# A change to a kernel

A Trainium2 kernel in raw Bass. Each change is traced through the code before it is run; then its result is given, and at the end why.

## The inputs

From the reference program:

~~~python
D_MODEL = 1024
BATCH = 1
SEQ = 512
DEPTH = 1
HEAD_DIM = 64
N_META = 16
BLOCK_Q = 128
PAD = BLOCK_Q - N_META
SEG_BLOCKS = 8
SUB = 64
RWKV_HEADS = 6
SB_HEADS = 5
FOX_HEADS = 5
RWKV_W = RWKV_HEADS * HEAD_DIM
SB_W = SB_HEADS * HEAD_DIM
FOX_W = FOX_HEADS * HEAD_DIM
DECAY_RANK = 64
ICLR_RANK = 64
N_BRANCH = 3
SHIFT_W = 3 * RWKV_W + DECAY_RANK + ICLR_RANK
REST_W = 3 * SB_W + 3 * FOX_W + FOX_HEADS + N_BRANCH * D_MODEL
D_IN = SHIFT_W + REST_W
N_GROUPS = 4
EXPERTS_PER_GROUP = 4
N_EXPERTS = N_GROUPS * EXPERTS_PER_GROUP
TOP_K = 2
D_EXPERT = 256
NORM_EPS = 1e-6
RWKV_LN_EPS = 64e-5
NEG_INF = -1e30
kernel_name = "hybrid_rwkv7_stickbreak_fox_hiermoe"
~~~

The reference program's inputs, by name, type and shape:

~~~text
x: float32 [1, 512, 1024]
meta_tokens: float32 [16, 1024]
norm1_g: float32 [1, 1024]
w_in: float32 [1, 1024, 6277]
rwkv_mu: float32 [1, 1280]
rwkv_w_up: float32 [1, 64, 384]
rwkv_w0: float32 [1, 384]
rwkv_a_up: float32 [1, 64, 384]
rwkv_a0: float32 [1, 384]
rwkv_k_k: float32 [1, 6, 64]
rwkv_k_a: float32 [1, 6, 64]
rwkv_r_k: float32 [1, 6, 64]
rwkv_ln_g: float32 [1, 384]
rwkv_ln_b: float32 [1, 384]
fox_f_b: float32 [1, 5]
fox_q_g: float32 [1, 64]
fox_k_g: float32 [1, 64]
w_p_rwkv: float32 [1, 384, 1024]
w_p_sb: float32 [1, 320, 1024]
w_p_fox: float32 [1, 320, 1024]
w_out: float32 [1, 1024, 1024]
norm2_g: float32 [1, 1024]
moe_wg: float32 [1, 1024, 4]
moe_bg: float32 [1, 4]
moe_we: float32 [1, 1024, 16]
moe_be: float32 [1, 16]
moe_w_gate: float32 [1, 16, 1024, 256]
moe_w_up: float32 [1, 16, 1024, 256]
moe_w_down: float32 [1, 16, 256, 1024]
~~~

## The kernel

This version passes the check below. Parts that the changes do not touch are left out, as marked.

~~~python
from contextlib import ExitStack
import concourse.bass as bass
from concourse import mybir
F32 = mybir.dt.float32
U32 = mybir.dt.uint32
I32 = mybir.dt.int32
ALU = mybir.AluOpType
ACT = mybir.ActivationFunctionType
AX = mybir.AxisListType.X
P = 128
D = 1024
DC = D // P
META = 16
SEQ = 512
L = META + SEQ
HALF = L // 2
NT = SEQ // P
HD = 64
RH, SH, FH = 6, 5, 5
RW, SW, FW = RH * HD, SH * HD, FH * HD
RC = RW // P
SHIFT_W = 3 * RW + 2 * HD
SC = SHIFT_W // P
# ... lines 24 to 30 left out
C_G = C_F + FH
PIECE = 256
RING = 3
# ... lines 34 to 41 stand in the diff
EPS = 1e-6
LN_EPS = 64e-5
DECAY = 0.6065306597126334
NEG = -1e30
EARLY_GATES = 5
# ... lines 47 to 55 stand in the diff
NOV = SEQ * 2 // (CAP + 1)
N_SUM = NR - 3
MAIN = [EPG * (r % 3) + r // 3 for r in range(NR)]
# ... lines 59 to 69 left out
PLAN = weight_slots()
# ... lines 71 to 80 left out
FOX_N = [META + P * (i + 1) for i in range(NT)]
# ... lines 82 to 86 left out
def hybrid_layer(nc, x, meta, g1, w_in, mu, w_up, w0, a_up, a0, k_k, k_a, r_k, ln_g, ln_b, f_b, q_g, k_g,
                 wp_r, wp_s, wp_f, w_out, g2, wg, bg, we, be, m_gate, m_up, m_down, out):
    n2_dram = nc.dram_tensor("n2_rows", [SEQ, D], F32, kind="Internal").ap()
    f_dram = nc.dram_tensor("forget_rows", [FH, L], F32, kind="Internal").ap()
    with ExitStack() as ctx:
        def sb(name, shape, dt=F32):
            return ctx.enter_context(nc.sbuf_tensor(name, shape, dt))
        sems = {}
        def sem(name):
            if name not in sems:
                sems[name] = ctx.enter_context(nc.semaphore(name))
            return sems[name]
        ctx.enter_context(nc.allow_non_contiguous_dma("small parameter vectors"))
        ps = ctx.enter_context(nc.psum_tensor("ps", [P, 8, 512], F32))
        psf = ps[:].rearrange("p b n -> p (b n)")
# ... lines 102 to 116 stand in the diff
        reset = sb("reset", [P, L])
        chan = sb("chan", [P, 64])
        g1c, muc, w0c, a0c = chan[:, 0:8], chan[:, 8:18], chan[:, 18:21], chan[:, 21:24]
# ... lines 120 to 134 left out
        f_min = sb("f_min", [P, 4])
        f_sum = sb("f_sum", [P, 4])
        f_inv = sb("f_inv", [P, 2])
# ... lines 138 to 144 stand in the diff
            if start is not None:
                at[0] = start
            n = 1
            for s in shape:
                n *= s
            v = arena[:, at[0]:at[0] + n]
            at[0] += n
            assert at[0] <= ARENA, at[0]
            if len(shape) == 2:
                v = v.rearrange("p (a b) -> p a b", a=shape[0])
            if len(shape) == 3:
                v = v.rearrange("p (a b c) -> p a b c", a=shape[0], b=shape[1])
            return v
        U = carve([SC, L + 1])
        QK = carve([10, L])
        QKV_flat = arena[:, SC * (L + 1):]
        V = carve([5, 2 * SW])
# ... lines 162 to 187 stand in the diff
        fcum = carve([L])
        s_a = carve([2, 2 * SEQ])
        carve([64])
# ... lines 191 to 230 left out
        w1 = [halves(part(after_wpr, W1N)), halves(yT_all[:].rearrange("p a b -> p (a b)")[:, 0:W1N]), halves(w1_c),
              halves(part(base, W1N)), halves(part(xs_at, W1N))]
        rows2 = lambda o: [part(o, D), part(o + D, D)]
        w2 = [rows2(0), rows2(W2N), [part(after_wpr + W1N, D), w2_c1], rows2(base + W1N), rows2(xs_at + W1N)]
# ... lines 235 to 270 left out
        for i, (_, cols) in enumerate(pieces):
# ... lines 272 to 277 left out
        def slot_sem(i):
            return sem(f"ring{i % RING}" if i < N_HOME else f"late{i - N_HOME}")
        groups = [(N_SHIFT + f // 4, "q", f // 2, f % 2) for f in range(20)] + [(N_SHIFT + 5 + f // 4, "v", f // 4, f % 4) for f in range(8)]
        groups += [(N_SHIFT + 6, "tail", 0, 4)]
        NF = len(groups)
# ... lines 283 to 296 stand in the diff
        issued, filled = {}, HEAD_FILL
        for key, n_ in pe_order:
            issued[key] = filled
            filled += n_
# ... lines 301 to 314 left out
            def done(ins, s=chain):
                count[s] = count.get(s, 0) + 1
                ins.then_inc(sem(s), 1)
                eng.wait_ge(sem(s), count[s])
            return done
        @block.sync
        def _(sp):
            sp.dma_start(h[:, 0, :], x[0:P, :]).then_inc(sem("tile_in0"), 16)
            sp.dma_start(metax[0:META, :], meta).then_inc(sem("meta_in"), 16)
# ... lines 324 to 326 left out
            def load_piece(i):
                col = 0
                for c0, n in pieces[i][1]:
                    sp.dma_start(slot(i)[:, :, col:col + n], wv[:, :, c0:c0 + n]).then_inc(slot_sem(i), 16)
# ... lines 331 to 333 left out
            for dst, src in ((muc, mu.rearrange("(c p) -> p c", p=P)),
# ... lines 335 to 339 left out
                sp.dma_start(dst, src).then_inc(par, 16)
# ... lines 341 to 344 left out
            for dst, src in ((lgc, ln_g.rearrange("(c p) -> p c", p=P)), (lbc, ln_b.rearrange("(c p) -> p c", p=P)),
# ... lines 346 to 353 left out
                sp.dma_start(dst, src).then_inc(par, 16)
            for i in range(RING, len(pieces)):
                if i < N_SHIFT + 3:
                    sp.wait_ge(sem("chunk_psum"), 2 * (i - RING + 1))
# ... lines 358 to 364 left out
            def gate_weights(n):
# ... lines 366 to 369 left out
                c0 = C_G + (n % 3) * D + (n // 3) * P
                sp.dma_start(weights_of_gate(n), wv[:, :, c0:c0 + P]).then_inc(sem(f"tile_in{n % 4}"), 16)
# ... lines 372 to 380 left out
            for dc in range(DC):
# ... lines 382 to 385 left out
                s = sem(f"late{dc % 2}")
                cs = slice(dc * P, dc * P + P)
                sp.dma_start(wpr[dc % 2][:, 0:3, :], wp_r[:, cs].rearrange("(c p) n -> p c n", p=P)).then_inc(s, 16)
                for b, w in ((1, wp_s), (2, wp_f)):
                    sp.dma_start(wpr[dc % 2][:, 3 * b:3 * b + 2, :], w[0:256, cs].rearrange("(c p) n -> p c n", p=P)).then_inc(s, 16)
                    lo = 64 * (b - 1)
                    sp.dma_start(wpr[dc % 2][lo:lo + 64, 3 * b + 2, :], w[256:320, cs]).then_inc(s, 16)
# ... lines 393 to 401 left out
            def expert_in(i):
                e, s, _ = PLAN[i]
                sp.dma_start(w1[s][:, 0, :, :], m_gate[e, :, :].rearrange("(p c) n -> p c n", c=DC)).then_inc(sem(f"moe_w{s}"), 16)
                sp.dma_start(w1[s][:, 1, :, :], m_up[e, :, :].rearrange("(p c) n -> p c n", c=DC)).then_inc(sem(f"moe_w{s}"), 16)
            def expert_out(i):
                e, s, _ = PLAN[i]
                for c in range(2):
                    sp.dma_start(w2[s][c], m_down[e, c * P:(c + 1) * P, :]).then_inc(sem(f"moe_d{s}"), 16)
# ... lines 410 to 441 left out
            with sp.Fori(0, NOV) as k:
                with sp.If(k < n_ov):
                    e = sp.value_load(ovi[0:1, bass.ds(k + 1, 1)], min_val=0, max_val=NE - 1)
                    sp.wait_ge(sem("down_psum"), k + NR)
                    for half, src in ((0, m_gate), (1, m_up)):
                        sp.dma_start(w1[0][:, half, :, :], src[bass.ds(e, 1), :, :].rearrange("e (p c) n -> p (e c) n", c=DC)).then_inc(sem("moe_w0"), 16)
# ... lines 448 to 456 left out
        def _(pool):
            done = follow(pool, "pool_chain")
            g = nc.gpsimd
            def masked(ap, fill_in, op, pattern, base_, mult, fill=0.0):
                done(g.memset(ap, fill_in))
                done(g.affine_select(out=ap, in_=ap, pattern=pattern, compare_op=op, fill=fill, base=base_,
                                     channel_multiplier=mult))
            done(g.memset(ident[:], 1.0))
            done(g.affine_select(out=ident[:], in_=ident[:], pattern=[[1, P]], compare_op=ALU.is_equal, fill=0.0, base=0,
# ... lines 466 to 476 stand in the diff
            for i in range(2):
# ... lines 478 to 487 stand in the diff
                for i in range(2):
                    q = slice(64 * i, 64 * i + 64)
                    a = mask_tmp[q, lv, :].rearrange("p (b w) -> p b w", b=nb)
                    done(g.memset(a, 1.0))
                    done(g.affine_select(out=a, in_=a, pattern=[[-2 * m, nb], [0, 2 * m]], compare_op=ALU.is_ge, fill=0.0, base=-m, channel_multiplier=1))
# ... lines 493 to 513 left out
            for m in range(6):
# ... lines 515 to 517 left out
                g.tensor_tensor(z, z, norm_rs[m % 2][q, :], ALU.mult).then_inc(sem("fnorm_done"), 1)
# ... lines 519 to 526 left out
            for i in range(NT):
                src = f_dram[:, 0:FOX_N[i]].rearrange("(a h) n -> a h n", a=1).broadcast_to([P, FH, FOX_N[i]])
                g.dma_start(fbias[:, :, FOX_AT[i]:FOX_AT[i + 1]], src).then_inc(sem("f_rows"), 16)
            pool.wait_ge(sem("f_rows"), 16 * (NT + 1))
            for i in range(NT):
                d = fbias[:, :, FOX_AT[i + 1] - P:FOX_AT[i + 1]]
                g.affine_select(out=d, in_=d, pattern=[[0, FH], [-1, P]], compare_op=ALU.is_ge, fill=NEG, base=0,
                                channel_multiplier=1).then_inc(sem("consts_ready"), 1)
# ... lines 535 to 548 left out
            def final_rows(col, s):
                g.indirect_dma_start(out=out[:, :], out_offset=bass.IndirectOffsetOnAxis(ap=dest[:, col:col + 1], axis=0),
                                     in_=yo[s], in_offset=None, bounds_check=SEQ - 1, oob_is_err=False).then_inc(sem(f"y_out{s}"), 16)
            def rows_back(col, s):
                g.indirect_dma_start(out=out[:, :], out_offset=bass.IndirectOffsetOnAxis(ap=dest[:, col:col + 1], axis=0),
                                     in_=yo[s], in_offset=None, bounds_check=SEQ - 1, oob_is_err=False, compute_op=ALU.add).then_inc(sem(f"y_out{s}"), 16)
# ... lines 555 to 598 left out
        def _(act):
# ... lines 600 to 629 left out
            def group_out():
                f = out_n[0]
                out_n[0] += 1
                _, kind, j, i = groups[f]
                act.wait_ge(sem("fill_psum"), f + 1)
                b = group_bank(f)
                if kind == "q":
                    dst = QK[:, j, i * HALF:(i + 1) * HALF]
# ... lines 638 to 652 left out
            def groups_out(key):
                while out_n[0] < NF and (DC * (out_n[0] + 1) if out_n[0] < NF - 1 else STEPS) <= issued[key]:
                    group_out()
# ... lines 656 to 665 left out
            for n, j in enumerate(chunk_at):
# ... lines 667 to 677 left out
                if n == 6:
                    log_norm(2)
                    log_exp_tables()
                    for c in range(RC):
                        done(a.activation(Kt[:, c, 0:L], Kt[:, c, 0:L], ACT.Exp, scale=-0.5), "rs_ready")
# ... lines 683 to 719 stand in the diff
                            if c >= 1:
                                act.wait_ge(sem("norm_psum"), c)
                            done(a.activation(tmp_shift[:, 0, :], QK[:, 4 + c, :], ACT.Square), "fsq_ready")
# ... lines 723 to 771 left out
            for u, (gi, i) in enumerate(FOX_UNITS):
                if len(FOX_GROUPS[gi]) == 2:
# ... lines 774 to 776 left out
                    a.activation(pT[:, u % 2, 1, 0:i + 1, :], ps[:, 3 * (u % 2) + 1, 0:(i + 1) * P].rearrange("p (k n) -> p k n", n=P), ACT.Copy).then_inc(sem("pTs_ready"), 1)
# ... lines 778 to 809 left out
            def hidden_T(t, s, slot_free):
# ... lines 811 to 813 left out
                a.activation(hT[:, s, :, :].rearrange("p c n -> p (c n)"), ps[:, 3, 0:2 * P], ACT.Copy).then_inc(sem("hT_ready"), 1)
            def silu(t, s, bank, slot_free):
# ... lines 816 to 818 left out
                a.activation(hg[:, s, 0:DE], ps[:, bank, 0:DE], ACT.Silu).then_inc(sem("silu_ready"), 1)
            def y_low(t, s, col, stores):
# ... lines 821 to 823 left out
                a.activation(yo[s][:, 0:512], ps[:, 4, :], ACT.Copy, scale=coef[:, col:col + 1]).then_inc(sem("y_low"), 1)
# ... lines 825 to 840 left out
        def _(dve):
            v = nc.vector
            done = follow(dve, "dve_chain")
            ts, tt, stt = v.tensor_scalar, v.tensor_tensor, v.scalar_tensor_tensor
# ... lines 845 to 856 left out
            for t in range(NT):
# ... lines 858 to 867 left out
                if t == 1:
                    dve.wait_ge(sem("xT_psum"), 2)
# ... lines 870 to 879 stand in the diff
                j = chunk_at[n]
                dve.wait_ge(sem("chunk_out"), n + 1)
                d_ = tmp_shift[:, 1, :]
                done(tt(d_, U[:, j, 0:L], U[:, j, 1:L + 1], ALU.subtract))
                done(stt(U[:, j, 1:L + 1], d_, muc[:, j:j + 1], U[:, j, 1:L + 1], ALU.mult, ALU.add), *s_)
# ... lines 885 to 895 left out
            dve.wait_ge(sem("consts_ready"), 1)
# ... lines 897 to 908 left out
            done(tt(BL, AL, tb[:], ALU.mult))
            for c in range(RC):
                done(ts(tb[:, c, :], tb[:, c, :], 1.0, kac[:, c:c + 1], ALU.subtract, ALU.mult))
                done(stt(KL[:, c, :], tb[:, c, :], 1.0, k_[:, c, :], ALU.add, ALU.mult))
                done(stt(tb[:, c, :], r_[:, c, :], rkc[:, c:c + 1], KL[:, c, :], ALU.mult, ALU.mult), "head_in")
# ... lines 914 to 927 stand in the diff
            done(v.memset(stat[:, 13:14], 0.0), "dve_phase")
            for c in range(RC):
# ... lines 930 to 932 left out
            done(v.tensor_copy(tc_[:], tb[:]), "bonus_moved")
            def gate_logits(n):
                dve.wait_ge(sem("gate_psum"), n + 1)
                done(v.tensor_copy(gate(n), ps[:, gate_bank(n), :]), "gate_out")
            dve.wait_ge(sem("g1_in"), PARAMS_B)
# ... lines 938 to 967 stand in the diff
            dve.wait_ge(sem("fill_out"), NF)
            done(tt(flog[:, 0:4, :], flog[:, 0:4, :], fb[:].rearrange("p (a n) -> p a n", a=1).broadcast_to([P, 4, FH]), ALU.add))
# ... lines 970 to 1034 left out
            dve.wait_ge(sem("consts_ready"), NT + 2)
# ... lines 1036 to 1049 left out
            for u, (gi, i) in enumerate(FOX_UNITS):
# ... lines 1051 to 1068 left out
                lo = 64 if nh == 1 else 0
# ... lines 1070 to 1075 left out
            for dc in range(DC):
                for b in range(3):
                    dve.wait_ge(sem("gate_ready"), n + 1)
                    dve.wait_ge(sem("proj_psum"), n + 1)
                    dst = merged[:, dc, :] if b == 0 else macc[:]
# ... lines 1081 to 1141 left out
            c1, c2 = c12[:, 0:NT], c12[:, NT:]
# ... lines 1143 to 1161 left out
            def rows_T(t, s, slot_free):
                for k in range(2):
# ... lines 1164 to 1166 left out
                    v.tensor_tensor(xgT[:, s, 4 * k:4 * k + 4, :], ps[:, k, :].rearrange("p (c n) -> p c n", c=4),
                                    g2p[:, 4 * k:4 * k + 4].rearrange("p (c a) -> p c a", a=1).broadcast_to([P, 4, P]), ALU.mult).then_inc(sem("xgT_ready"), 1)
            def gated(t, s, bank):
                dve.wait_ge(sem("silu_ready"), t + 1)
                v.tensor_tensor(hg[:, s, 0:DE], hg[:, s, 0:DE], ps[:, bank, DE:], ALU.mult).then_inc(sem("hg_ready"), 1)
# ... lines 1172 to 1176 left out
            def y_final(t, s, ss, col):
                for k, landed_, s_ in ((0, "down_low", "y_low"), (1, "down_psum", "y_high")):
                    dve.wait_ge(sem(landed_), t + 1)
                    cols = slice(512 * k, 512 * k + 512)
                    stt(yo[s][:, cols], ps[:, 4 + k, :], coef[:, col:col + 1], so_far[:, ss, cols], ALU.mult, ALU.add).then_inc(sem(s_), 1)
# ... lines 1182 to 1219 left out
            with dve.Fori(0, NOV) as k:
                with dve.If(k < n_ov):
# ... lines 1222 to 1235 left out
                    v.tensor_scalar(tok, d1, SEQ + 0.5, -float(SEQ), ALU.is_gt, ALU.mult).then_inc(sem("ov_step"), 1)
# ... lines 1237 to 1247 left out
        def _(pe):
            mm = nc.tensor.matmul
            tr = nc.tensor.transpose
# ... lines 1251 to 1299 left out
            def head_sums(k):
# ... lines 1301 to 1305 left out
                src = Bt if k < RC else tb
# ... lines 1307 to 1310 left out
            for i in range(N_SHIFT):
                if i >= 1:
                    pe.wait_ge(slot_sem(i), landed[i])
                for j in range(2):
# ... lines 1315 to 1320 left out
                    if n == 5:
                        pe.wait_ge(sem("consts_ready"), 1)
# ... lines 1323 to 1353 left out
            def fill_qkv(count):
                for _ in range(count):
                    next(qkv_steps, None)
# ... lines 1357 to 1367 left out
            def fill(count):
                for _ in range(count):
                    next(gate_steps, None)
            fill_qkv(4 * DC)
            for k in range(RC, 2 * RC):
                head_sums(k)
                fill_qkv(DC)
            fill_qkv(HEAD_FILL - 7 * DC)
            pe.wait_ge(sem("act_phase"), 1)
            pe.wait_ge(sem("dve_phase"), 1)
            pe.wait_ge(sem("head_out"), 2 * RC)
# ... lines 1379 to 1450 stand in the diff
                    if c >= 2:
# ... lines 1452 to 1458 stand in the diff
                        for q in quads:
                            mm(ps[q, 6, 128:128 + CH], KtT[q, c, :], VT[q, c, :], start=True, stop=False)
                            ins = mm(ps[q, 6, 128:128 + CH], BtT[q, c, :], Usb[q, :], start=False, stop=True)
                        ins.then_inc(sem("s_psum"), 1)
                    for q in quads:
# ... lines 1464 to 1468 left out
                    if p == 1 and 1 <= c <= 6:
                        pe.wait_ge(sem("fsq_ready"), c)
                        if c >= 2:
                            pe.wait_ge(sem("fms_ready"), c - 1)
                        for hf in range(2):
                            ins = mm(ps[:, hf, 0:HALF], head_ones[:], tmp_shift[:, 0, hf * HALF:(hf + 1) * HALF], start=True, stop=True)
                        ins.then_inc(sem("norm_psum"), 1)
            pe.wait_ge(sem("y_out_rwkv"), NCH * RC)
            fill(2)
            pe.wait_ge(sem("act_phase"), 2)
            for c in range(RC):
                if c >= 1:
                    pe.wait_ge(sem("ln_used"), c)
                for q, z in enumerate((yT[0], Rt)):
                    mm(ps[:, q, :], head_ones[:], z[:, c, 0:SEQ], start=True, stop=True).then_inc(sem("ln_psum"), 1)
                fill((5, DC)[c] if c < 2 else 0)
# ... lines 1485 to 1490 left out
            for gi, grp in enumerate(SB_GROUPS):
                nh, room = len(grp), SB_FILL[gi]
                for i in (2, 3, 4, 1, 0) if gi == 0 else (1, 2, 3, 4, 0):
# ... lines 1494 to 1500 left out
                    for j, hh in enumerate(grp):
                        cq, bq = qchunk("sb", hh, 0)
                        ck, _ = qchunk("sb", hh, 1)
# ... lines 1504 to 1533 left out
            def scores(u):
# ... lines 1535 to 1543 left out
                for j, k0, k1 in parts[0:len(parts) if len(grp) == 2 else len(parts) // 2]:
                    hh = grp[j]
                    cq, bq = qchunk("fox", hh, 0)
                    ck, _ = qchunk("fox", hh, 1)
# ... lines 1548 to 1557 left out
            for u, (gi, i) in enumerate(FOX_UNITS):
# ... lines 1559 to 1571 left out
                pe.wait_ge(sem("pTs_ready"), sum(len(FOX_GROUPS[g_]) for g_, _ in FOX_UNITS[:u + 1]))
# ... lines 1573 to 1581 left out
            for dc in range(DC):
                pe.wait_ge(sem(f"late{dc % 2}"), LATE_IN + 16 * 5 * (dc // 2 + 1))
                bank = lambda b: (0, 1, 2, 3, 4, 5)[(n + b) % 6]
# ... lines 1585 to 1749 left out
def kernel(**inputs):
# ... lines 1751 to 1756 left out
    for name in _INS:
# ... lines 1758 to 1761 left out
        args.append(nc.dram_tensor("in_" + name, a.shape, _mybir.dt.from_np(a.dtype), kind="ExternalInput").ap())
# ... lines 1763 to 1766 left out
~~~

## The check

Each version is built for the chip and then run in the instruction-level simulator with its race detector on. The run must end, and the outputs must be finite and agree with the reference within bounds. A version can fail by a data race, a semaphore race, a deadlock, NaN or inf, wrong values, a read of memory that it has not written, or a refusal by the build. The simulator fills memory that was never written with NaN and refuses most reads of bytes that still belong to an earlier tile. The race detector takes semaphore waits and drains, with what follows from them, as order. Queue order serves between TensorE's matmuls and transposes, except in the row-tile case below; on another engine it does not order a compute instruction's write after an earlier compute instruction's read, whatever the distance. It also counts as data races, when nothing orders them, two engines on one PSUM bank and 32-partition quadrant, reads included; two matmuls from different row tiles of one tiling mode into one bank and quadrant; and two Pool instructions in which different Q7 cores both read or both write the same 16 partitions, the cores being counted from each operand's start partition. A wait on an engine's compute instruction covers its earlier compute instructions. Most reads of SBUF or PSUM bytes last written under another tensor's name are refused, padding included.

## Change 1, to the kernel above

~~~diff
--- before.py
+++ after.py
@@ -34,8 +34,10 @@
 WARM = (27, 3, 9)
 RING_W = FW + FH
 CH = 64
-NCH = -(-L // CH)
+NCH = SEQ // CH
 LP = NCH * CH
+DECAY_W = META + 1 + NCH * (CH + 1)
+POOL_BUFS = 4 * 3 + 4
 NG, EPG = 4, 4
 NE = NG * EPG
 DE = 256
@@ -47,9 +49,10 @@
 EARLY_SLOTS = 3
 SHIFT_ORDER = (4, 1, 2, 0, 3)
 PARAMS_A, PARAMS_B = 16 * 8, 16 * 14
-INIT_FILL = 9
+META_FILL = (("gram", 3), ("H1", 1), ("G1", 2), ("H2", 1), ("G2", 2), ("H3", 1), ("G3", 2), ("U", 2), ("S", 0))
 TURN_FILL = 5
 LEVEL_FILL = 3
+W_FILL = 4
 CAP = 96
 NR = NE * CAP // P
 T_SPLIT = 4
@@ -102,15 +105,11 @@
         ident = sb("ident", [P, P])
         ones = sb("ones", [P, P])
         head_ones = sb("head_ones", [P, P])
-        tri_le = sb("tri_le", [P, P])
         tri_lt = sb("tri_lt", [P, P])
         tri_sb = sb("tri_sb", [P, P])
-        neg_sb = sb("neg_sb", [P, P])
-        neg_fox = sb("neg_fox", [P, P])
         neg_ones = sb("neg_ones", [P, P])
         ident2 = sb("ident2", [P, CH])
         strict_st = sb("strict_st", [P, CH])
-        strict_ts = sb("strict_ts", [P, CH])
         incl_st = sb("incl_st", [P, CH])
         lev_ts = sb("lev_ts", [P, 6, CH], U32)
         lev_st = sb("lev_st", [P, 6, CH], U32)
@@ -138,7 +137,7 @@
         h = sb("h", [P, NT, D])
         yT_all = sb("yT_all", [P, 9, SEQ])
         yT = [yT_all[:, 3 * i:3 * i + 3, :] for i in range(3)]
-        ARENA = 40700
+        ARENA = 41100
         arena = sb("arena", [P, ARENA])
         at = [0]
         def carve(shape, dt=F32, start=None):
@@ -162,26 +161,35 @@
         flog = carve([5, FH])
         nT = carve([DC, L])
         base = at[0]
-        At = carve([RC, LP], start=base)
-        Rt, Bt, Kt = carve([RC, LP]), carve([RC, LP]), carve([RC, LP])
-        Pc = carve([RC, NCH * (CH + 1)])
+        At = carve([RC, L], start=base)
+        Rt, Bt, Kt = carve([RC, L]), carve([RC, L]), carve([RC, L])
+        Pc = carve([RC, DECAY_W])
         tc_ = carve([RC, L])
+        ta_at = at[0]
         ta = carve([RC, L])
         tb = carve([RC, L])
         un_at = at[0]
-        un = [carve([NCH, CH]) for _ in range(12)]
-        AtT, BtT, KtT, VT, NTm, Nm, AKT, RBT, RKT, Tm, TTm, Hm = un
-        W1T = carve([NCH, CH])
-        W2 = carve([NCH, CH])
-        Ssb = carve([CH])
+        un = [carve([NCH, CH]) for _ in range(POOL_BUFS)]
+        RKTs, RBTs, NTs, Ts = ([un[4 * p + i] for p in range(RC)] for i in range(4))
+        W1Ts, W2s = NTs, Ts
+        AtT, AKT, TTm, Hm = un[4 * RC:]
+        body = lambda z, p: z[:, p, META:L].rearrange("p (n t) -> p n t", t=CH)
+        S0 = carve([RC, CH])
         Usb = carve([CH])
         tmp_shift = carve([2, L])
-        ring = carve([RING, DC * RING_W], start=un_at)
-        assert at[0] <= un_at + 14 * NCH * CH
+        m_at = [un_at + 8 * LP]
+        def meta_buf(w):
+            m_at[0] += RC * w
+            assert m_at[0] <= un_at + 12 * LP
+            return arena[:, m_at[0] - RC * w:m_at[0]].rearrange("p (a n) -> p a n", a=RC)
+        mNT, mT, mTT, mH, mAKT = (meta_buf(META) for _ in range(5))
+        mBT, mKT, mVT, mAKV, mU = (meta_buf(CH) for _ in range(5))
+        ring = carve([RING, DC * PIECE], start=un_at)
+        assert at[0] <= un_at + POOL_BUFS * LP
         xs = carve([NT, D], start=base)
         metax = carve([D])
-        late = [arena[:, 0:DC * RING_W], arena[:, base + 4 * RC * LP + RC * NCH * (CH + 1) + RC * L:][:, 0:DC * RING_W]]
-        norm_rs = [tmp_shift[:, 1, :], arena[:, base + 4 * RC * LP + RC * NCH * (CH + 1) + RC * L + DC * RING_W:][:, 0:L]]
+        late = [arena[:, 0:DC * RING_W], arena[:, ta_at:ta_at + DC * RING_W]]
+        norm_rs = [tmp_shift[:, 1, :], arena[:, ta_at + DC * RING_W:ta_at + DC * RING_W + L]]
         assert DC * RING_W + L <= 2 * RC * L
         mask_tmp = yT[0][:, 0, 0:6 * CH].rearrange("p (a b) -> p a b", a=6)
         fbias = carve([FH, FOX_AT[NT]], start=base)
@@ -283,14 +291,12 @@
         STEPS = (NF + 1) * DC
         last_group = lambda i: max(f for f in range(NF) if groups[f][0] == i)
         scan_fill = lambda p, c: (2, 0 if 1 <= c <= 6 else 4 if c == NCH - 1 else 2, 0)[p]
-        pe_order = []
+        pe_order = [(("meta", k_), n_) for k_, n_ in META_FILL]
         for p_ in range(RC):
-            for k_ in range(4):
-                pe_order.append((("tr", p_, k_), TURN_FILL if k_ == 3 else 0))
-            pe_order.append((("init", p_), INIT_FILL))
+            pe_order.append((("turn", p_), TURN_FILL))
             for lv_ in range(1, 6):
                 pe_order.append((("H", p_, lv_), 2 + LEVEL_FILL))
-            pe_order += [(("w1", p_), 0), (("akv", p_), 2), (("w2", p_), 3)]
+            pe_order.append((("w", p_), W_FILL))
             pe_order += [(("y", p_, c_), scan_fill(p_, c_)) for c_ in range(NCH)]
         last_fill = [k_ for k_, _ in pe_order].index(("H", RC - 1, 5))
         HEAD_FILL = STEPS - sum(n_ for _, n_ in pe_order[:last_fill])
@@ -466,11 +472,8 @@
                                  channel_multiplier=-1), "ident_ready")
             done(g.memset(ones[:], 1.0))
             done(g.memset(neg_ones[:], -1.0))
-            masked(tri_le[:], 1.0, ALU.is_ge, [[1, P]], 0, -1)
             masked(tri_lt[:], 1.0, ALU.is_gt, [[1, P]], 0, -1)
             masked(tri_sb[:], -1.0, ALU.is_ge, [[-1, P]], 0, 1)
-            masked(neg_sb[:], 0.0, ALU.is_gt, [[1, P]], 0, -1, NEG)
-            masked(neg_fox[:], 0.0, ALU.is_ge, [[-1, P]], 0, 1, NEG)
             done(g.memset(head_ones[:], 0.0))
             for i in range(2):
                 done(g.memset(head_ones[64 * i:64 * i + 64, 64 * i:64 * i + 64], 1.0))
@@ -478,10 +481,10 @@
                 q = slice(64 * i, 64 * i + 64)
                 masked(ident2[q, :], 1.0, ALU.is_equal, [[1, CH]], 0, -1)
                 masked(strict_st[q, :], 1.0, ALU.is_gt, [[1, CH]], 0, -1)
-                masked(strict_ts[q, :], 1.0, ALU.is_gt, [[-1, CH]], 0, 1)
                 masked(incl_st[q, :], 1.0, ALU.is_ge, [[1, CH]], 0, -1)
             done(g.memset(reset[:], 1.0))
-            done(g.memset(reset[:, 0:L:CH], 0.0), "consts_ready")
+            done(g.memset(reset[:, 0:1], 0.0))
+            done(g.memset(reset[:, META:L:CH], 0.0), "consts_ready")
             for lv in range(6):
                 m = 1 << lv
                 nb = CH // (2 * m)
@@ -683,37 +686,50 @@
                 if n == 7:
                     act.wait_ge(sem("cum_ready"), RC)
                     for c in range(RC):
-                        pv = Pc[:, c, :].rearrange("p (n t) -> p n t", t=CH + 1)
-                        done(a.activation(pv[:, 0:NCH - 1, 1:], tc_[:, c, 0:(NCH - 1) * CH].rearrange("p (n t) -> p n t", t=CH), ACT.Exp, scale=-DECAY))
-                        done(a.activation(pv[:, NCH - 1, 1:1 + L % CH], tc_[:, c, (NCH - 1) * CH:L], ACT.Exp, scale=-DECAY))
+                        pv = Pc[:, c, META + 1:].rearrange("p (n t) -> p n t", t=CH + 1)
+                        done(a.activation(Pc[:, c, 1:META + 1], tc_[:, c, 0:META], ACT.Exp, scale=-DECAY))
+                        done(a.activation(pv[:, :, 1:], body(tc_, c), ACT.Exp, scale=-DECAY))
                         done(a.activation(tc_[:, c, :], tc_[:, c, :], ACT.Exp, scale=DECAY), "decay_ready")
             done(a.activation(stat[:, 8:9], stat[:, 0:1], ACT.Copy), "act_phase")
             act.wait_ge(sem("g1_in"), PARAMS_B)
             done(a.mul(qg8, qgc, 0.125))
             while DC * (out_n[0] + 1) <= HEAD_FILL:
                 group_out()
+            flat = lambda z: z.rearrange("p n t -> p (n t)")
+            act.wait_ge(sem("n_psum"), 1)
+            for b, dst in ((7, mVT), (5, mKT), (1, mBT)):
+                done(a.activation(flat(dst), ps[:, b, 0:RC * CH], ACT.Copy), "x_out")
+            groups_out(("meta", "gram"))
+            for lv in range(1, 4):
+                act.wait_ge(sem("H_psum"), lv)
+                done(a.activation(flat(mH), ps[:, 4, 0:RC * META], ACT.Copy), "H_ready")
+                if lv == 1:
+                    done(a.activation(flat(mAKV), ps[:, 1, 0:RC * CH], ACT.Copy), "akv_ready")
+                groups_out(("meta", f"G{lv}"))
+            act.wait_ge(sem("w2_psum"), 1)
+            done(a.activation(flat(mU), ps[:, 5, 0:RC * CH], ACT.Copy), "w2_ready")
+            groups_out(("meta", "S"))
             for p in range(RC):
-                for q, dst in enumerate((AtT, BtT, KtT, VT)):
-                    act.wait_ge(sem("tr_psum"), 4 * p + q + 1)
-                    done(a.activation(dst.rearrange("p n t -> p (n t)"), psf[:, 3072 * (q % 2):3072 * (q % 2) + LP], ACT.Copy), "tr_used")
-                    groups_out(("tr", p, q))
-                groups_out(("init", p))
+                act.wait_ge(sem("nt_psum"), p + 1)
+                done(a.activation(flat(AtT), ps[:, 1, :], ACT.Copy), "at_ready")
+                groups_out(("turn", p))
                 for lv in range(1, 6):
-                    act.wait_ge(sem("H_psum"), 5 * p + lv)
-                    done(a.activation(Hm.rearrange("p n t -> p (n t)"), psf[:, 2048:2048 + LP], ACT.Copy), "H_ready")
+                    act.wait_ge(sem("H_psum"), 3 + 5 * p + lv)
+                    done(a.activation(flat(Hm), ps[:, 5, :], ACT.Copy), "H_ready")
+                    if lv in (2, 4):
+                        done(a.activation(body(At if lv == 2 else Kt, p), ps[:, 7, :].rearrange("p (n t) -> p n t", t=CH), ACT.Copy), "x_out")
                     groups_out(("H", p, lv))
+                act.wait_ge(sem("G_psum"), 3 + 5 * p + 5)
+                done(a.activation(flat(Hm), ps[:, 6, :], ACT.Copy), "akv_ready")
                 act.wait_ge(sem("w1_psum"), p + 1)
-                done(a.activation(W1T.rearrange("p n t -> p (n t)"), psf[:, 0:LP], ACT.Copy), "w1_ready")
-                act.wait_ge(sem("akv_psum"), p + 1)
-                done(a.activation(Hm.rearrange("p n t -> p (n t)"), psf[:, 3072:3072 + LP], ACT.Copy), "akv_ready")
-                act.wait_ge(sem("w2_psum"), p + 1)
-                done(a.activation(W2.rearrange("p n t -> p (n t)"), psf[:, 2048:2048 + LP], ACT.Copy), "w2_ready")
-                groups_out(("w2", p))
+                done(a.activation(flat(W1Ts[p]), ps[:, 5, :], ACT.Copy), "w1_ready")
+                done(a.activation(body(Bt, p), ps[:, 7, :].rearrange("p (n t) -> p n t", t=CH), ACT.Copy), "x_out")
+                act.wait_ge(sem("w2_psum"), p + 2)
+                done(a.activation(flat(W2s[p]), ps[:, 0, :], ACT.Copy), "w2_ready")
+                groups_out(("w", p))
                 for c in range(NCH):
                     act.wait_ge(sem("y_psum"), NCH * p + c + 1)
-                    w = min(CH, L - c * CH)
-                    o = max(0, META - c * CH)
-                    done(a.activation(yT[0][:, p, c * CH + o - META:c * CH + w - META], ps[:, 5 + 2 * (c % 2), o:w], ACT.Copy), "y_out_rwkv")
+                    done(a.activation(yT[0][:, p, c * CH:(c + 1) * CH], ps[:, 5 + 2 * (c % 2), 0:CH], ACT.Copy), "y_out_rwkv")
                     groups_out(("y", p, c))
                     if p == 1:
                         if c < 6:
@@ -870,10 +886,8 @@
                     done(tt(nT[:, :, 0:META], ps[:, 7, 0:DC * META].rearrange("p (c n) -> p c n", c=DC), gain(DC, META), ALU.mult), "nT_meta")
             chunks_out(NT - 1, T_SPLIT)
             r_, k_, v_ = U[:, 0:3, 1:], U[:, 3:6, 1:], U[:, 6:9, 1:]
-            AL, RL, BL, KL = (z[:, :, 0:L] for z in (At, Rt, Bt, Kt))
+            AL, BL, KL = (z[:, :, 0:L] for z in (At, Bt, Kt))
             halves_of = lambda z: z.rearrange("p (a b) -> p a b", a=2)
-            for t_ in (At, Rt, Bt, Kt):
-                done(v.memset(t_[:, :, L:LP], 0.0))
             done(v.memset(Pc[:], 1.0))
             dve.wait_ge(sem("params_in"), PARAMS_A)
             def mixed(n, *s_):
@@ -914,14 +928,10 @@
             mixed(8)
             dve.wait_ge(sem("decay_ready"), RC)
             for c in range(RC):
-                pv = Pc[:, c, :].rearrange("p (n t) -> p n t", t=CH + 1)
-                for dst, src, o, sgn in ((At, At, 0, -1.0), (Rt, None, 1, 1.0)):
-                    for n0, n1, w in ((0, NCH - 1, CH), (NCH - 1, NCH, L % CH)):
-                        lo = n0 * CH
-                        hi = lo + (n1 - n0) * w
-                        so = dst[:, c, lo:hi].rearrange("p (n t) -> p n t", t=w)
-                        si = so if src is not None else r_[:, c, lo:hi].rearrange("p (n t) -> p n t", t=w)
-                        done(stt(so, si, sgn, pv[:, n0:n1, o:o + w], ALU.mult, ALU.mult))
+                pv = Pc[:, c, META + 1:].rearrange("p (n t) -> p n t", t=CH + 1)
+                for dst, src, o, sgn in ((At, At, 0, -1.0), (Rt, r_, 1, 1.0)):
+                    done(stt(dst[:, c, 0:META], src[:, c, 0:META], sgn, Pc[:, c, o:o + META], ALU.mult, ALU.mult))
+                    done(stt(body(dst, c), body(src, c), sgn, pv[:, :, o:o + CH], ALU.mult, ALU.mult))
             done(tt(BL, BL, tc_[:], ALU.mult))
             done(tt(KL, KL, tc_[:], ALU.mult))
             mixed(9)
@@ -938,30 +948,52 @@
             done(tt(rw[:], rw[:], g2c.rearrange("p (c a) -> p c a", a=1).broadcast_to([P, DC, NG + NE]), ALU.mult))
             dve.wait_ge(sem("consts_ready"), 2)
             bc = lambda m_: m_.rearrange("p (a t) -> p a t", a=1).broadcast_to([P, NCH, CH])
+            bm = lambda m_: m_[:, 0:META].rearrange("p (a t) -> p a t", a=1).broadcast_to([P, RC, META])
+            bank = lambda b: ps[:, b, :].rearrange("p (n t) -> p n t", t=CH)
+            mbank = lambda b: ps[:, b, 0:RC * META].rearrange("p (n t) -> p n t", t=META)
+            done(v.tensor_copy(mT, bm(ident2[:])))
+            done(v.tensor_copy(mTT, bm(ident2[:])))
+            dve.wait_ge(sem("n_psum"), 1)
+            done(tt(mNT, mbank(6), bm(strict_st[:]), ALU.mult))
+            done(v.copy_predicated(mT, bm(lev_ts[:, 0, :]), mbank(4)))
+            done(v.copy_predicated(mTT, bm(lev_st[:, 0, :]), mbank(6)), "T_ready")
+            done(tt(mAKT, mbank(0), bm(strict_st[:]), ALU.mult), "x_out")
+            for lv in range(1, 4):
+                dve.wait_ge(sem("G_psum"), lv)
+                if lv < 3:
+                    done(v.copy_predicated(mT, bm(lev_ts[:, lv, :]), mbank(6)))
+                done(v.copy_predicated(mTT, bm(lev_st[:, lv, :]), mbank(0)), "T_ready")
+            dve.wait_ge(sem("s_psum"), 1)
+            done(tt(S0, ps[:, 7, 0:RC * CH].rearrange("p (a n) -> p a n", a=RC), Pc[:, :, META:META + 1].broadcast_to([P, RC, CH]), ALU.mult), "S_ready")
             for p in range(RC):
-                done(v.tensor_copy(Tm[:], bc(ident2[:])))
-                done(v.tensor_copy(TTm[:], bc(ident2[:])))
-                for q, (dst, msk) in enumerate(((AKT, strict_st), (RKT, incl_st), (NTm, strict_st), (RBT, incl_st), (Nm, strict_ts))):
-                    dve.wait_ge(sem("g_psum"), 5 * p + q + 1)
-                    done(tt(dst[:], psf[:, 1024 * (2 + q % 2):1024 * (2 + q % 2) + LP].rearrange("p (n t) -> p n t", t=CH), bc(msk[:]), ALU.mult), "g_used")
-                done(v.copy_predicated(Tm[:], bc(lev_ts[:, 0, :]), Nm[:]))
-                done(v.copy_predicated(TTm[:], bc(lev_st[:, 0, :]), NTm[:]), "T_ready")
+                Tm, NTm = Ts[p], NTs[p]
+                done(v.tensor_copy(Tm, bc(ident2[:])))
+                done(v.tensor_copy(TTm, bc(ident2[:])))
+                dve.wait_ge(sem("n_psum"), p + 2)
+                done(v.copy_predicated(Tm, bc(lev_ts[:, 0, :]), bank(4)))
+                done(v.copy_predicated(TTm, bc(lev_st[:, 0, :]), bank(6)))
+                dve.wait_ge(sem("nt_psum"), p + 1)
+                done(tt(NTm, bank(0), bc(strict_st[:]), ALU.mult), "T_ready")
                 for lv in range(1, 6):
+                    if lv in (1, 3, 5):
+                        dve.wait_ge(sem("H_psum"), 3 + 5 * p + lv)
+                        dst, msk = ((AKT, strict_st), (RKTs[p], incl_st), (RBTs[p], incl_st))[lv // 2]
+                        done(tt(dst, bank(7), bc(msk[:]), ALU.mult), "x_out")
+                    dve.wait_ge(sem("G_psum"), 3 + 5 * p + lv)
                     if lv < 5:
-                        dve.wait_ge(sem("G_psum"), 9 * p + 2 * lv - 1)
-                        done(v.copy_predicated(Tm[:], bc(lev_ts[:, lv, :]), psf[:, 3072:3072 + LP].rearrange("p (n t) -> p n t", t=CH)))
-                    dve.wait_ge(sem("G_psum"), 9 * p + min(2 * lv, 9))
-                    done(v.copy_predicated(TTm[:], bc(lev_st[:, lv, :]), psf[:, 0:LP].rearrange("p (n t) -> p n t", t=CH)), "T_ready")
-                done(v.memset(Ssb[:], 0.0), "S_ready")
+                        done(v.copy_predicated(Tm, bc(lev_ts[:, lv, :]), bank(6)))
+                    done(v.copy_predicated(TTm, bc(lev_st[:, lv, :]), bank(4)), "T_ready")
+                Ssb = S0[:, p, :]
                 for c in range(NCH):
                     dve.wait_ge(sem("u_psum"), NCH * p + c + 1)
                     if c == 0:
-                        dve.wait_ge(sem("w2_ready"), p + 1)
-                    done(tt(Usb[:], ps[:, 6, 0:CH], W2[:, c, :], ALU.add), "U_ready")
+                        dve.wait_ge(sem("w2_ready"), p + 2)
+                    done(tt(Usb, ps[:, 6, 0:CH], W2s[p][:, c, :], ALU.add), "U_ready")
                     if c < NCH - 1:
-                        dve.wait_ge(sem("s_psum"), (NCH - 1) * p + c + 1)
-                        done(tt(Ssb[:], ps[:, 6, 128:128 + CH], Ssb[:], ALU.add))
-                        done(ts(Ssb[:], Ssb[:], Pc[:, p, c * (CH + 1) + CH:(c + 1) * (CH + 1)], None, ALU.mult), "S_ready")
+                        dve.wait_ge(sem("s_psum"), 1 + (NCH - 1) * p + c + 1)
+                        done(tt(Ssb, ps[:, 6, 128:128 + CH], Ssb, ALU.add))
+                        e = META + 1 + c * (CH + 1) + CH
+                        done(ts(Ssb, Ssb, Pc[:, p, e:e + 1], None, ALU.mult), "S_ready")
                     if p == RC - 1 and c == 2:
                         dve.wait_ge(sem("fill_out"), NF)
                         gate_logits(0)
@@ -1379,72 +1411,104 @@
             pe.wait_ge(sem("fill_out"), 2)
             pe.wait_ge(sem("consts_ready"), 2)
             quads = [slice(0, 64), slice(64, 128)]
-            def units(bank, lhs, rhs, acc=None, c0=0, c1=NCH):
-                for c in range(c0, c1):
-                    for q in quads:
-                        ins = mm(psf[q, 512 * bank + c * CH:512 * bank + (c + 1) * CH], lhs(q, c), rhs(q, c), start=True, stop=True)
+            half = lambda q, n=CH: slice(CH * q, CH * q + n)
+            def meta_units(bank, w, lhs, rhs, m, k=CH, start=True, stop=True):
+                for p in range(RC):
+                    for q in range(2):
+                        ins = mm(ps[half(q, m), bank, p * w:(p + 1) * w], lhs(half(q, k), p), rhs(half(q, k), p), start=start, stop=stop, skip_group_check=not (start and stop))
                 return ins
+            mfill = dict(META_FILL)
+            mrow = lambda z, n: (lambda q, p: z[q, p, 0:n])
+            mid = lambda q, p: ident2[q, :]
+            meta_units(4, META, mrow(At, CH), mrow(Bt, META), CH)
+            meta_units(6, META, mrow(Bt, CH), mrow(At, META), CH)
+            meta_units(0, META, mrow(Kt, CH), mrow(At, META), CH)
+            meta_units(7, CH, lambda q, p: U[q, 6 + p, 1:1 + CH], mid, CH)
+            meta_units(5, CH, mrow(Kt, CH), mid, CH)
+            meta_units(1, CH, mrow(Bt, CH), mid, CH).then_inc(sem("n_psum"), 1)
+            fill_qkv(mfill["gram"])
+            msq = lambda z: mrow(z, META)
+            for lv in range(1, 4):
+                pe.wait_ge(sem("T_ready"), lv)
+                if lv == 1:
+                    pe.wait_ge(sem("x_out"), 4)
+                    meta_units(1, CH, msq(mAKT), mrow(mVT, CH), META, META)
+                meta_units(4, META, msq(mNT), msq(mT), META, META).then_inc(sem("H_psum"), 1)
+                fill_qkv(mfill[f"H{lv}"])
+                pe.wait_ge(sem("H_ready"), lv)
+                if lv < 3:
+                    meta_units(6, META, msq(mTT), msq(mH), META, META)
+                meta_units(0, META, msq(mH), msq(mTT), META, META).then_inc(sem("G_psum"), 1)
+                fill_qkv(mfill[f"G{lv}"])
+            pe.wait_ge(sem("T_ready"), 4)
+            pe.wait_ge(sem("akv_ready"), 1)
+            meta_units(5, CH, msq(mTT), mrow(mAKV, CH), META, META).then_inc(sem("w2_psum"), 1)
+            fill_qkv(mfill["U"])
+            pe.wait_ge(sem("w2_ready"), 1)
             for p in range(RC):
-                cm = lambda z: (lambda q, c: z[q, p, c * CH:(c + 1) * CH])
-                um = lambda z: (lambda q, c: z[q, c, :])
-                idq = lambda q, c: ident2[q, :]
-                vsrc = lambda q, c: U[q, 6 + p, 1 + c * CH:1 + min((c + 1) * CH, L)]
-                if p >= 1:
-                    pe.wait_ge(sem("w1_ready"), p)
-                    pe.wait_ge(sem("akv_ready"), p)
-                for k, z in enumerate((At, Bt, Kt)):
-                    if k == 1 and p >= 1:
+                for q in range(2):
+                    o, r = ps[half(q), 7, p * CH:(p + 1) * CH], half(q, META)
+                    mm(o, mKT[r, p, :], mVT[r, p, :], start=True, stop=False, skip_group_check=True)
+                    ins = mm(o, mBT[r, p, :], mU[r, p, :], start=False, stop=True, skip_group_check=True)
+            ins.then_inc(sem("s_psum"), 1)
+            def product(bank, q, c, lhs, rhs, f_in, f_out):
+                r = half(q ^ f_in)
+                return mm(ps[half(q ^ f_out), bank, c * CH:(c + 1) * CH], lhs(r, c), rhs(r, c), start=True, stop=True)
+            def side_by_side(*products):
+                for c in range(NCH):
+                    for one in products:
+                        for q in range(2):
+                            ins = product(one[0], q, c, *one[1:])
+                return ins
+            idq = lambda r, c: ident2[r, :]
+            for p in range(RC):
+                cm = lambda z: (lambda r, c: z[r, p, META + c * CH:META + (c + 1) * CH])
+                um = lambda z: (lambda r, c: z[r, c, :])
+                vsrc = lambda r, c: U[r, 6 + p, 1 + META + c * CH:1 + META + (c + 1) * CH]
+                Tm, NTm, W1T, W2, RKT, RBT = Ts[p], NTs[p], W1Ts[p], W2s[p], RKTs[p], RBTs[p]
+                BtT, KtT, VT = (body(z, p) for z in (Bt, Kt, At))
+                if p == 0:
+                    pe.wait_ge(sem("T_ready"), 4)
+                side_by_side((4, cm(At), cm(Bt), 0, 0), (6, cm(Bt), cm(At), 0, 1)).then_inc(sem("n_psum"), 1)
+                if p == 2:
+                    pe.wait_ge(sem("fms_ready"), 6)
+                side_by_side((0, cm(Bt), cm(At), 0, 0), (1, cm(At), idq, 0, 1)).then_inc(sem("nt_psum"), 1)
+                fill_qkv(TURN_FILL)
+                extra = ((cm(Kt), cm(At)), (vsrc, idq), (cm(Kt), cm(Rt)), (cm(Kt), idq), (cm(Bt), cm(Rt)))
+                for lv in range(1, 6):
+                    if lv == 1 and p == 0:
+                        pe.wait_ge(sem("S_ready"), 1)
+                    if lv == 1 and p >= 1:
                         pe.wait_ge(sem("y_out_rwkv"), NCH * p)
-                    if k == 0 and p == 2:
-                        pe.wait_ge(sem("fms_ready"), 6)
-                    if k == 2:
-                        pe.wait_ge(sem("tr_used"), 4 * p + 1)
-                    units(6 * (k % 2), cm(z), idq).then_inc(sem("tr_psum"), 1)
-                pe.wait_ge(sem("tr_used"), 4 * p + 2)
-                units(6, vsrc, idq, c1=NCH - 1)
-                w = L - (NCH - 1) * CH
-                for q in quads:
-                    ins = mm(psf[q, 3072 + (NCH - 1) * CH:3072 + NCH * CH], At[q, p, LP - CH:LP], ident2[q, :], start=True, stop=True)
-                for q in quads:
-                    ins = mm(psf[q.start:q.start + w, 3072 + (NCH - 1) * CH:3072 + NCH * CH], vsrc(q, NCH - 1), ident2[q, :], start=True, stop=True)
-                ins.then_inc(sem("tr_psum"), 1)
-                fill_qkv(TURN_FILL)
-                for k, (lhs, rhs) in enumerate(((Kt, At), (Kt, Rt), (Bt, At), (Bt, Rt), (At, Bt))):
-                    if k >= 2:
-                        pe.wait_ge(sem("g_used"), 5 * p + k - 1)
-                    if k < 2 and p >= 1:
-                        pe.wait_ge(sem("w2_ready"), p)
-                        pe.wait_ge(sem("y_out_rwkv"), NCH * p)
-                    if k == 1:
-                        pe.wait_ge(sem("tr_used"), 4 * p + 4)
-                    units(4 + 2 * (k % 2), cm(lhs), cm(rhs)).then_inc(sem("g_psum"), 1)
-                fill_qkv(INIT_FILL)
-                pe.wait_ge(sem("g_used"), 5 * p + 5)
-                pe.wait_ge(sem("tr_used"), 4 * p + 4)
-                for lv in range(1, 6):
-                    pe.wait_ge(sem("T_ready"), 6 * p + lv)
-                    units(4, um(NTm), um(Tm)).then_inc(sem("H_psum"), 1)
+                    if (p, lv) != (0, 1):
+                        pe.wait_ge(sem("x_out"), 4 + 6 * p + lv - 1)
+                    pe.wait_ge(sem("T_ready"), 4 + 6 * p + lv)
+                    side_by_side((5, um(NTm), um(Tm), 0, 1), (7, *extra[lv - 1], 0, 0)).then_inc(sem("H_psum"), 1)
                     fill_qkv(2)
-                    pe.wait_ge(sem("H_ready"), 5 * p + lv)
+                    pe.wait_ge(sem("H_ready"), 3 + 5 * p + lv)
                     if lv < 5:
-                        units(6, um(TTm), um(Hm)).then_inc(sem("G_psum"), 1)
-                    units(0, um(Hm), um(TTm)).then_inc(sem("G_psum"), 1)
+                        side_by_side((6, um(TTm), um(Hm), 1, 0), (4, um(Hm), um(TTm), 1, 1)).then_inc(sem("G_psum"), 1)
+                    else:
+                        side_by_side((6, um(AKT), um(VT), 0, 1), (4, um(Hm), um(TTm), 1, 1)).then_inc(sem("G_psum"), 1)
                     if (p, lv) == (RC - 1, 5):
                         pe.wait_ge(sem("fill_out"), NF)
                         fill(LEVEL_FILL)
                     fill_qkv(LEVEL_FILL)
-                pe.wait_ge(sem("T_ready"), 6 * p + 6)
-                units(0, um(AtT), um(TTm)).then_inc(sem("w1_psum"), 1)
-                units(6, um(AKT), um(VT)).then_inc(sem("akv_psum"), 1)
+                pe.wait_ge(sem("T_ready"), 4 + 6 * p + 6)
+                pe.wait_ge(sem("at_ready"), p + 1)
+                pe.wait_ge(sem("x_out"), 4 + 6 * p + 5)
+                side_by_side((5, um(AtT), um(TTm), 1, 0), (7, cm(Bt), idq, 0, 0)).then_inc(sem("w1_psum"), 1)
+                pe.wait_ge(sem("akv_ready"), p + 2)
+                side_by_side((0, um(TTm), um(Hm), 1, 0)).then_inc(sem("w2_psum"), 1)
                 more = fill if p == RC - 1 else fill_qkv
-                more(2)
-                pe.wait_ge(sem("akv_ready"), p + 1)
-                units(4, um(TTm), um(Hm)).then_inc(sem("w2_psum"), 1)
-                more(3)
+                more(W_FILL)
                 pe.wait_ge(sem("w1_ready"), p + 1)
-                pe.wait_ge(sem("w2_ready"), p + 1)
+                pe.wait_ge(sem("w2_ready"), p + 2)
+                pe.wait_ge(sem("x_out"), 4 + 6 * p + 6)
+                Ssb = S0[:, p, :]
                 for c in range(NCH):
-                    pe.wait_ge(sem("S_ready"), NCH * p + c + 1)
+                    if c >= 1:
+                        pe.wait_ge(sem("S_ready"), 1 + (NCH - 1) * p + c)
                     for q in quads:
                         ins = mm(ps[q, 6, 0:CH], W1T[q, c, :], Ssb[q, :], start=True, stop=True)
                     ins.then_inc(sem("u_psum"), 1)
@@ -1452,7 +1516,7 @@
                         pe.wait_ge(sem("y_out_rwkv"), NCH * p + c - 1)
                     yq = lambda q: ps[q, 5 + 2 * (c % 2), 0:CH]
                     for q in quads:
-                        mm(yq(q), Ssb[q, :], Rt[q, p, c * CH:(c + 1) * CH], start=True, stop=False)
+                        mm(yq(q), Ssb[q, :], Rt[q, p, META + c * CH:META + (c + 1) * CH], start=True, stop=False)
                         mm(yq(q), VT[q, c, :], RKT[q, c, :], start=False, stop=False)
                     pe.wait_ge(sem("U_ready"), NCH * p + c + 1)
                     if c < NCH - 1:
~~~

### Trace

1. Hunks in order.
- Constants: `NCH` 9→8, `LP` 576→512, `DECAY_W` = 16+1+8·65 = 537, `POOL_BUFS` = 16, fill tables.
- `tri_le`, `neg_sb`, `neg_fox`, `strict_ts` go, with their Pool masks. `ARENA` becomes 41100.
- Carving: `At/Rt/Bt/Kt` become [3, 528]. There are 16 pool buffers with per-pair `RKTs/RBTs/NTs/Ts`, aliases `W1Ts`/`W2s`, meta buffers, `S0`, and a narrower ring.
- `pe_order` gains meta keys.
- `reset` zeroes column 0, then 16, 80, and so on.
- ACT, DVE and PE: a 16-token meta phase builds `S0`, then 8 chunks per pair run with flipped halves on banks 0, 1, 4 to 7. Semaphores: `n_psum`, `nt_psum`, `x_out`, `at_ready`, plus re-counted `T_ready`, `H_psum`, `G_psum`, `w2_*`, `akv_ready`, `s_psum`, `S_ready`.

2. Space. U 5290, QK 5280, V 3200, flog 25, nT 4224 give base 18019. Adding 6336 + 1611 + 1584 + 3168 gives `un_at` 30718. Then 8192 + 192 + 64 + 1056 ends at 40222, or 160888 bytes of the 164400-byte arena. The arena itself grows by 1600 bytes. The five mask tensors (four 512-byte, one 256-byte row) return 2304, so the SBUF total shrinks.

3. Decay indexing. `Pc` is set to 1.0, then columns 1..16 take the meta cumulants, and `pv` starts at 17 with column 0 of each chunk left at 1. `At` reads offset 0 and `Rt` offset 1, in both parts. `S0` is scaled by `Pc[:, :, 16:17]`, the decay after token 15. The chunk scale reads `META + 1 + c * (CH + 1) + CH`, which is `pv[c, 64]`. All agree with `reset`.

4. Are partitions 16..63 read unwritten in the meta phase? `mH` copies `ps[:, 4, 0:48]` on all 128 partitions, while H matmuls write only 16 per half. Bank 4 was first written by `meta_units(4, META, mrow(At, CH), ..., CH)`, with M = 64. Banks 6 and 0 likewise have M = 64, and banks 7, 5 and 1 have 64×192 written before any read. Stale rows never enter a product, because `msq` and `mVT[r]` use K = 16. Closed by the M = CH operands.

5. Meta algebra. Bank 4 is A·B as [t,s], bank 6 its transpose, bank 0 K·A as [s,t]. Three levels (m = 2, 4, 8) complete a 16-block. `mU` = T·AKV through `mTT`. The state is KᵀV + BᵀU in bank 7, one closed group per (p, q), so a later `start=True` clears no open group.

6. Halves. `product` reads half q^f_in and writes q^f_out. Bank 6 with (0,1) makes `TTm` flipped; bank 4 keeps `Tm` straight. H (0,1) is flipped; G (TTm, Hm, 1, 0) is straight for `Tm`, (Hm, TTm, 1, 1) flipped for `TTm`. `AtT` and AKV are flipped. W1 and W2 with (1,0) come out straight, as the scan needs. Values are consistent.

7. Row tiles into one bank and quadrant. Within each `side_by_side`, a bank's two row tiles write different halves. Mapping changes need a completed wait, among them:
- Bank 6, meta to flipped n: `T_ready` ≥ 4. Scan to the next n: `U_ready` 8p+8.
- Bank 0, nt straight to w2 flipped: `T_ready`; back again: `w2_ready`.
- Bank 1, meta to flipped AtT: `akv_ready`, implied by the later waits. Norm sums to p=2 change the tiling mode, so there `fms_ready` 6 serves for ACT's reads of banks 0 and 1.
- Bank 5, flipped w1 to straight y: `w1_ready`; y to H: `y_out_rwkv` 8p.
All are covered. These waits also order the ACT and DVE evacuations against PE reuse.

8. Counts. `x_out`: 4 in meta (three ACT, one DVE), then six per pair. At p=0, lv=3 PE asks for 6: lv1 DVE gives 5, lv2 ACT gives 6, and each is awaited before the next `H_psum`. At p=2 the last wait is 22 = 4+18. `T_ready`: 4+6p+6 ends at 22. `H_psum`/`G_psum`: 3+15 = 18. `S_ready`: 1+7p+c; c=7, p=2 needs 22, and 1+21 are given. `w2_ready` and `akv_ready`: p+2. With two producers of `x_out`, only the complete total meets a wait, so no semaphore race.

9. Overwriting inputs. VT goes into `At` after lv2; the last `At` read is lv1's (Kt, At). KtT replaces `Kt` after lv4; its last read was lv3's. BtT replaces `Bt` after the W1 step, past lv5's (Bt, Rt). ACT writes only after the matching `H_psum` or `w1_psum`. `W2s[p]` reuses `Ts[p]`, last read by H at lv5. `W1Ts[p]` reuses `NTs[p]` likewise. The scan waits for `x_out` 4+6p+6.

10. Ring overlay. The meta buffers occupy words 4096..5296 of the pool, in ring slot 2 (4096..6143). DVE copies `mT` before waiting on `n_psum`. Could PE still read weights there? Piece 5 (semaphore `ring2`, but weights in `homes[0]`, not in slot 2) serves groups 0..3, the first 32 steps. `fill_qkv(4 * DC)` precedes the second `head_sums`, whose result DVE apparently takes before `bonus_moved`; that wait line is left out. The former Tm, pool words 5184..5759, also lay in this slot's range, without that proving safety. `Ts[0]`, in slot 0, is written after `n_psum`, which follows 114−3 = 111 steps, past groups 4..11.

11. Fill deadlock. `STEPS` = 240. Entries before H(2,5): meta 14, then 34+16, 34+6, and 25, total 129, so `HEAD_FILL` = 111. Groups 0..12 are evacuated at the head; group 13 ends at step 112 and leaves at key G1 (115). Group 15 starts at 121, in H3. Group 14 leaves at G3 (121). Group 15 ends at 128 and leaves at H(0,1) (130), before group 17 starts at 137. H(2,5) has issued = 240, so the tail leaves before `fill_out` NF matters. Piece 8 is now wanted inside the head; its load wait is left out, so that point stays open.

12. Removed names and padding. No printed surviving line uses the four masks. The padding memsets go with the padding: every body is exactly 8·64. The hunk's `fbias` at base spans 6720 words and now reaches 384 words into `Pc`. `Pc` is last read by DVE in the scan, and LN still uses `Rt` afterwards. The Pool wait before the `fbias` load is left out.

13. `fcum` at base+6720 and `s_a` at base+7248..9295 follow. `tc_` moves from 8667 to 7947, so `s_a` overlaps more of the bonus. It overlapped before too; the order of the readers is left out, so no fault can be shown.

14. Weighing. No printed line yields a certain fault. Remaining risk lies in moved overlays (`s_a` over `tc_`, piece 8 in the head) behind unseen waits. The riskiest new access shown is `VT` written over `At`, closed by `act.wait_ge(sem("H_psum"), 3 + 5 * p + lv)` and the PE wait on `x_out`. The forecast is a pass.

Verdict before the run: it passes the check (chance of passing: 71 in 100).

### Result

The version failed with a semaphore race.

~~~text
SemaphoreRace: DVE (I-2110) increments semaphore 183:x_out from 3 to 4 and is not ordered after Activation (I-1104)'s wait for it >= 1, which can be met by Activation (I-1102) (incremented it to 1) and also by this update: on hardware the wait may pass after either.
~~~

## Trying a fix

The change gives `x_out` two producers. ACT's `done` raises it for `mVT`, `mKT`, `mBT`, then waits for ACT's own count; the first wait, I-1104, asks for 1. DVE's `mAKT` update, I-2110, starts from the same `n_psum` and took `x_out` from 3 to 4 in this run, but nothing orders it after that wait, nor after I-1102's increment. Either update can meet the wait. DVE's local counts, 1 in meta and 3 per pair, have the same fault. The fix gives each producer its own semaphore: ACT keeps `x_out` (3, then 3 per pair) and DVE takes the freed name `g_used` (1, then 3 per pair). PE must wait on both. Before level `lv` they stand at 3 + 3p + (lv - 1) // 2 and 1 + 3p + lv // 2.

~~~diff
--- before.py
+++ after.py
@@ -958,5 +958,5 @@
             done(v.copy_predicated(mT, bm(lev_ts[:, 0, :]), mbank(4)))
             done(v.copy_predicated(mTT, bm(lev_st[:, 0, :]), mbank(6)), "T_ready")
-            done(tt(mAKT, mbank(0), bm(strict_st[:]), ALU.mult), "x_out")
+            done(tt(mAKT, mbank(0), bm(strict_st[:]), ALU.mult), "g_used")
             for lv in range(1, 4):
                 dve.wait_ge(sem("G_psum"), lv)
@@ -979,5 +979,5 @@
                         dve.wait_ge(sem("H_psum"), 3 + 5 * p + lv)
                         dst, msk = ((AKT, strict_st), (RKTs[p], incl_st), (RBTs[p], incl_st))[lv // 2]
-                        done(tt(dst, bank(7), bc(msk[:]), ALU.mult), "x_out")
+                        done(tt(dst, bank(7), bc(msk[:]), ALU.mult), "g_used")
                     dve.wait_ge(sem("G_psum"), 3 + 5 * p + lv)
                     if lv < 5:
@@ -1432,5 +1432,6 @@
                 pe.wait_ge(sem("T_ready"), lv)
                 if lv == 1:
-                    pe.wait_ge(sem("x_out"), 4)
+                    pe.wait_ge(sem("x_out"), 3)
+                    pe.wait_ge(sem("g_used"), 1)
                     meta_units(1, CH, msq(mAKT), mrow(mVT, CH), META, META)
                 meta_units(4, META, msq(mNT), msq(mT), META, META).then_inc(sem("H_psum"), 1)
@@ -1482,5 +1483,6 @@
                         pe.wait_ge(sem("y_out_rwkv"), NCH * p)
                     if (p, lv) != (0, 1):
-                        pe.wait_ge(sem("x_out"), 4 + 6 * p + lv - 1)
+                        pe.wait_ge(sem("x_out"), 3 + 3 * p + (lv - 1) // 2)
+                        pe.wait_ge(sem("g_used"), 1 + 3 * p + lv // 2)
                     pe.wait_ge(sem("T_ready"), 4 + 6 * p + lv)
                     side_by_side((5, um(NTm), um(Tm), 0, 1), (7, *extra[lv - 1], 0, 0)).then_inc(sem("H_psum"), 1)
@@ -1497,5 +1499,6 @@
                 pe.wait_ge(sem("T_ready"), 4 + 6 * p + 6)
                 pe.wait_ge(sem("at_ready"), p + 1)
-                pe.wait_ge(sem("x_out"), 4 + 6 * p + 5)
+                pe.wait_ge(sem("x_out"), 3 + 3 * p + 2)
+                pe.wait_ge(sem("g_used"), 1 + 3 * p + 3)
                 side_by_side((5, um(AtT), um(TTm), 1, 0), (7, cm(Bt), idq, 0, 0)).then_inc(sem("w1_psum"), 1)
                 pe.wait_ge(sem("akv_ready"), p + 2)
@@ -1505,5 +1508,5 @@
                 pe.wait_ge(sem("w1_ready"), p + 1)
                 pe.wait_ge(sem("w2_ready"), p + 2)
-                pe.wait_ge(sem("x_out"), 4 + 6 * p + 6)
+                pe.wait_ge(sem("x_out"), 3 + 3 * p + 3)
                 Ssb = S0[:, p, :]
                 for c in range(NCH):
~~~

Each semaphore now has one producer that waits for its own count, so no foreign update can meet a wait. The PE thresholds sum to the old totals at every level and end at 12 for `x_out` and 10 for `g_used`, exactly what is produced. No space moves. The new risk is small, one more semaphore. What remains is a second fault hidden by the first, in the moved overlays or in piece 8 wanted inside the head, behind unprinted waits. Chance of passing: 72 in 100.

The patched version deadlocked.

~~~text
DeadlockException: Deadlock detected!
simulate(): machine quiescent with 45 timeline(s) still parked — deadlock:
  core 0 I-122: parked on SemWait { wait: SyncWait { sync_type: semaphore, id: 116, ant_name: Some("gate_psum"), wait_mode: sem_ge_imm, wait_value: Some(5), wait_reg: None }, receive_overhead_ns: 0 }
  core 0 I-1445: parked on SemWait { wait: SyncWait { sync_type: semaphore, id: 202, ant_name: Some("z_psum"), wait_mode: sem_ge_imm, wait_value: Some(2), wait_reg: None }, receive_overhead_ns: 8 }
  core 0 I-1447: parked on DeviceAcquire { device: Engine { engine: Activation, component: WAIT_STAGE }, role: OTHER, parts: DeviceParts { mask: 65535, mode: 0 } }
  core 0 I-1449: parked on DeviceAcquire { device: Engine { engine: Activation, component: WAIT_STAGE }, role: OTHER, parts: DeviceParts { mask: 65535, mode: 0 } }
[cut]
~~~

### A second try, on top of the first

The semaphore race is gone; this deadlock it hid now shows. SP's I-122 waits for `gate_psum` at 5 and ACT's I-1445 for `z_psum` at 2, so the scan has ended and gate steps ran short. A gate likely takes DC = 8. Outside left-out lines PE formerly ran 3 + 2 + 3 before the last scan, then 2 + 5 + 8: 23. The change makes 2 + 3 into `W_FILL` = 4, so 7 precede the scan, 22 in all. The ninth chunk and its likely unprinted step go too. With one step per chunk 32 falls to 30; with two, 41 to 38: either way a full gate is lost, and DVE likely waits for it. A repair adds two gate steps: one before the last scan, one after. A larger `W_FILL` would also shift QKV fill.

~~~diff
--- before.py
+++ after.py
@@ -1505,5 +1505,5 @@
                 side_by_side((0, um(TTm), um(Hm), 1, 0)).then_inc(sem("w2_psum"), 1)
                 more = fill if p == RC - 1 else fill_qkv
-                more(W_FILL)
+                more(W_FILL + 1 if p == RC - 1 else W_FILL)
                 pe.wait_ge(sem("w1_ready"), p + 1)
                 pe.wait_ge(sem("w2_ready"), p + 2)
@@ -1542,5 +1542,5 @@
                         ins.then_inc(sem("norm_psum"), 1)
             pe.wait_ge(sem("y_out_rwkv"), NCH * RC)
-            fill(2)
+            fill(3)
             pe.wait_ge(sem("act_phase"), 2)
             for c in range(RC):
~~~

Eight gate steps again precede the last scan. With one step per chunk, 19 follow it as before, then 24 and 32 at the layer norm; with two, the total is 40, still a whole gate. `HEAD_FILL` and the QKV schedule stay, since only the last pair's gate fill grows. The per-chunk step is unprinted, so the shortfall could be larger, and the later overlays `s_a` and `fbias` have not yet been proven by a run. Chance of passing: 66 in 100.

The patched version passed the check.

The run confirms that both faults are gone; the patched version was not run on a chip. It cures the race by giving each engine its own semaphore, and gives up none of the change. In try 1, "have the same fault" is true only of the meta phase: in the pairs DVE's waits are met beforehand, and PE orders the increments. Try 2's steps per chunk and per gate were guesses at left-out lines, and neither added step was tested alone. The printed part of the deadlock message names no engine for I-122 or I-1445 either; SP and ACT were inferred there.

## Why change 1 failed

The rule comes from the check and the message: an increment that a wait does not count, but that could stand in for one that it counts, must be ordered after that wait or after the increments that the wait counts. Before the change the helper's private count was a true count, because ACT alone incremented `tr_used` and DVE alone incremented `g_used`.

The second fault follows another rule. PE runs the gate matmuls as filler in its own program order, so a gate that another engine waits for must be complete before PE waits on work behind that engine. Formerly 3 + 2 + 3 steps before the last scan, the scan's own steps, 2 + 5 + 8 after it and a further `fill(DC)` in the left-out lines supplied them. A smaller filler and one chunk fewer broke that sum. The run bears out a shortfall; its exact size rests on left-out lines.

By the code a chip would not get wrong data from the racing pair. An early ACT wait releases only copies to other buffers; `groups_out(("meta", "gram"))` finds no further group due. PE needs all four increments, and both engines next wait for PE's `H_psum` or `G_psum`. Not run on a chip.

The trace in hindsight. Step 8 went wrong: "With two producers of `x_out`, only the complete total meets a wait, so no semaphore race." It counted only PE's waits, though the printed body of `done` ends with `eng.wait_ge(sem(s), count[s])`. Listing ACT's waits for 1, 2 and 3 and DVE's for 1 beside PE's shows the race before any run. PE's totals in step 8 do add up. Step 14's "No printed line yields a certain fault" falls with that sentence.

Step 11 followed the QKV fill to its end and stopped there. It did not recount the gate fill of the last pair, where `more(2)` and `more(3)` became `more(W_FILL)` with 4, and where one chunk fewer is scanned. The lost step in the printed lines was visible; how many the chunks supply was not.

Step 2 also miscounts. Four tensors are removed, not five: `tri_le`, `neg_sb` and `neg_fox` at 512 bytes per partition and `strict_ts` at 256, which is 1792 bytes rather than 2304. That still exceeds the arena's 1600-byte growth, so its conclusion holds.

Step 9 calls lv3's product the last read of `Kt`, but lv4's own `(cm(Kt), idq)` reads it too. ACT overwrites `Kt` only after that product's `H_psum`, so the order is still safe.

To carry over. When a change lets two engines increment one semaphore through a helper that also waits on its own per-engine count, list those hidden waits beside the consumer's and check, for each wait, that every increment it does not count is ordered after it or after the increments that it counts. When it shortens a loop or merges filler counts, recount every stream of work that the filler carries, up to each wait that depends on it.
